# A change to a kernel

A Trainium2 kernel in Tile. Each change is traced through the code before it is run; then its result is given, and at the end why.

## The inputs

From the reference program:

~~~python
D_MODEL = 1024
BATCH = 1
SEQ = 1024
DEPTH = 2
CHUNK = 64
N_META = 16
EPS = 1e-6
GLA_HEADS = 4
GLA_DV = D_MODEL // 2 // GLA_HEADS
GLA_DK = GLA_DV // 2
GLA_LOWRANK = 16
GLA_TAU = 16.0
FOX_DH = 64
FOX_HEADS = D_MODEL // 2 // FOX_DH
Q_BLOCK = 128
FORGET_BIAS_INIT = 4.0
D_FF = 128 * (-(-8 * D_MODEL // (3 * 128)))
CONV_W = 3
GLA_WIDTH = GLA_HEADS * GLA_DV
FOX_WIDTH = FOX_HEADS * FOX_DH
MIX_WIDTH = GLA_WIDTH + FOX_WIDTH
IN_SIZES = (GLA_HEADS * GLA_DK, GLA_HEADS * GLA_DK, GLA_WIDTH, GLA_WIDTH, GLA_LOWRANK,
            FOX_WIDTH, FOX_WIDTH, FOX_WIDTH, FOX_HEADS)
N_IN = sum(IN_SIZES)
kernel_name = "hymba_style_gla_fox_convffn_streaming"
_drawn_inputs = setup_inputs
def setup_inputs(seed: int = 0) -> dict:
    key = jax.random.key(seed)
    ks = jax.random.split(key, 16)
    def nrm(k, shape, scale):
        return jax.random.normal(k, shape, jnp.float32) * scale
    return {
        'x': nrm(ks[0], (BATCH, SEQ, D_MODEL), 1.0),
        'meta_tokens': nrm(ks[1], (N_META, D_MODEL), 1.0),
        'attn_norm': 1.0 + nrm(ks[2], (DEPTH, D_MODEL), 0.02),
        'w_in': nrm(ks[3], (DEPTH, D_MODEL, N_IN), D_MODEL ** -0.5),
        'w_alpha_up': nrm(ks[4], (DEPTH, GLA_LOWRANK, GLA_HEADS * GLA_DK), GLA_LOWRANK ** -0.5),
        'b_alpha': nrm(ks[5], (DEPTH, GLA_HEADS * GLA_DK), 0.1),
        'b_forget': FORGET_BIAS_INIT + nrm(ks[6], (DEPTH, FOX_HEADS), 0.5),
        'gla_norm': 1.0 + nrm(ks[7], (DEPTH, GLA_WIDTH), 0.02),
        'fox_norm': 1.0 + nrm(ks[8], (DEPTH, FOX_WIDTH), 0.02),
        'w_out': nrm(ks[9], (DEPTH, MIX_WIDTH, D_MODEL), MIX_WIDTH ** -0.5),
        'ffn_norm': 1.0 + nrm(ks[10], (DEPTH, D_MODEL), 0.02),
        'w_up': nrm(ks[11], (DEPTH, D_MODEL, 2 * D_FF), D_MODEL ** -0.5),
        'conv_w': nrm(ks[12], (DEPTH, CONV_W, 2 * D_FF), CONV_W ** -0.5),
        'conv_b': nrm(ks[13], (DEPTH, 2 * D_FF), 0.02),
        'w_down': nrm(ks[14], (DEPTH, D_FF, D_MODEL), D_FF ** -0.5),
        'final_norm': 1.0 + nrm(ks[15], (D_MODEL,), 0.02),
    }
def setup_inputs(seed=0):
    import zlib
    import numpy as np
    out = dict(_drawn_inputs(seed))
    spreads = {}
    factors = {'gla_norm': 5.837,
     'fox_norm': 3.224,
     'ffn_norm': 3.241,
     'conv_b': 3.03,
     'final_norm': 2.872}
    for name, (base, spread) in spreads.items():
        noise = np.random.default_rng([zlib.crc32(name.encode()), seed]).standard_normal(out[name].shape)
        drawn = base * np.exp(spread * noise) if base else spread * noise
        out[name] = __import__('jax').numpy.asarray(drawn.astype(out[name].dtype))
    for name, factor in factors.items():
        out[name] = (out[name] * factor).astype(out[name].dtype)
    return out
~~~

## The kernel

This version passes the check below. Parts that the changes do not touch are left out, as marked.

~~~python
from contextlib import ExitStack
import numpy as np
import concourse.bass as bass
import concourse.tile as tile
from concourse import mybir
from concourse._compat import with_exitstack
from concourse.masks import make_identity
F32 = mybir.dt.float32
F32R = mybir.dt.float32r
BF16 = mybir.dt.bfloat16
AF = mybir.ActivationFunctionType
ALU = mybir.AluOpType
AX = mybir.AxisListType
PSUM = bass.MemoryType.PSUM
DRAM = bass.MemoryType.DRAM
D = 1024
SEQ = 1024
DEPTH = 2
META = 16
T = META + SEQ
KD = D // 128
NFF = 22
EPS = 1e-6
BIG = 3.0e38
CH = [(0, 400), (400, 384), (784, 256)]
CH_LAST = [(14, 386), (400, 384), (784, 256)]
# ... lines 27 to 36 stand in the diff
V_AN, V_FN, V_BA, V_CW, V_CB, V_GN, V_XN, V_BF = 0, 8, 16, 18, 150, 194, 198, 202
NV = 203
V_FIN = DEPTH * NV
FGROUPS = [(0, 4), (4, 4), (8, 4), (12, 4), (16, 3), (19, 3)]
NSPLIT = 4
class Slots:
    def __init__(self):
        self.free = []
        self.lent = []
    def add(self, pool, n, prefix):
        ids = [(pool, f"{prefix}{i}") for i in range(n)]
        self.free += ids
        return ids
    def drop(self, ids):
        for i in ids:
            self.free.remove(i)
    def get(self, dtype, name, shape=(128, T), first=()):
        id = next((i for i in self.free if i in first), None) or next(i for i in self.free if i not in self.lent)
        self.free.remove(id)
        pool, tag = id
        t = pool.tile(list(shape), dtype, tag=tag, name=name)
        return Slot(t, id)
    def put(self, *slots):
        for s in slots:
            self.free.append(s.id)
class Slot:
    def __init__(self, t, id):
        self.t, self.id = t, id
    def __getitem__(self, i):
        return self.t[i]
class PsumTags:
    def __init__(self, tags):
        self.tags = tags
    def tile(self, shape, dtype, tag, name):
        pool, bufs = self.tags[tag]
        return pool.tile(shape, dtype, tag=tag, name=name, bufs=bufs)
class Work:
    def __init__(self):
        self.q, self.left, self.boxes, self.debt = [], 0.0, [], 0.0
    def after(self, box):
        i = self.boxes.index(box) + 1
# ... lines 78 to 96 left out
class Kern:
    def __init__(self, ctx, tc, hT0, wm, wd, vec, wau, out):
        self.tc, self.nc, self.ctx = tc, tc.nc, ctx
        self.hT0, self.wm, self.wd, self.wau_d, self.out = hT0, wm, wd, wau, out
# ... lines 101 to 105 left out
        self.ident = c.tile([128, 128], F32, name="ident")
        make_identity(nc, self.ident[:])
# ... lines 108 to 123 left out
    def v(self, lyr, off, i=0, rows=slice(None)):
# ... lines 125 to 165 left out
    def mm3(self, ps, w, x, c0, n, first, last):
        nc = self.nc
        (wh, wl), (xh, xl) = w, x
        nc.tensor.matmul(ps, wh, xh[:, c0:c0 + n], start=first, stop=False)
        nc.tensor.matmul(ps, wl, xh[:, c0:c0 + n], start=False, stop=False)
        nc.tensor.matmul(ps, wh, xl[:, c0:c0 + n], start=False, stop=last)
# ... lines 172 to 175 left out
    def unit(self, pp, box, src, ks, xs, c0, n, evac, before=None):
# ... lines 177 to 180 left out
        if not box.get("ahead"):
            box["ahead"] = True
            nxt = box["work"].after(box)
# ... lines 184 to 186 left out
        ps = pp.tile([128, 512], F32, tag="mm", name="mm")
# ... lines 188 to 194 left out
    def add_tile(self, work, pp, src, xs, chunks, evac, ks=range(KD), w=None, before=None):
        box = {"src": src, "work": work}
        if w is not None:
            box["w"] = w
        work.boxes.append(box)
        for j, (c0, n) in enumerate(chunks):
            work.add(self.unit(pp, box, src, ks, xs, c0, n, evac, (before or {}).get(j)), len(ks) * 3 * mm_us(n))
    def dense3(self, pp, w, xs, chunks, evac):
        pss = [pp.tile([128, 512], F32, tag="mm", name="mm") for _ in chunks]
# ... lines 204 to 208 left out
        for (c0, n), ps in zip(chunks, pss):
            evac(ps[:, :n], c0, n)
    def rsqrt(self, out, v, y0, a, pin=False, scale=1.0):
# ... lines 212 to 218 left out
        nc.vector.scalar_tensor_tensor(out=a, in0=y0, scalar=-0.5 * scale, in1=y0, op0=ALU.mult, op1=ALU.mult)
        nc.vector.tensor_tensor(out=a, in0=a, in1=v, op=ALU.mult)
        nc.vector.scalar_tensor_tensor(out=out, in0=a, scalar=1.5, in1=y0, op0=ALU.add, op1=ALU.mult)
    def norm_begin(self, tp, gain):
        s = self.slots
        return {"x": [(s.get(F32R, f"xh{k}"), s.get(F32R, f"xl{k}")) for k in range(KD)],
                "r": s.get(F32, "r"), "gain": gain, "tp": tp, "done": set(), "fed": set()}
    def norm_feed(self, nm, k, h, c0, n, add=None):
        self.norm_split(nm, k, h, c0, n)
        self.norm_square(nm, h, c0, n, add)
    def norm_split(self, nm, k, h, c0, n):
        nc = self.nc
        if nm["gain"] is not None:
            xh, xl = nm["x"][k]
            nc.scalar.mul(xh[:, c0:c0 + n], h, nm["gain"](k))
            nc.vector.scalar_tensor_tensor(out=xl[:, c0:c0 + n], in0=h, scalar=nm["gain"](k),
                                           in1=xh[:, c0:c0 + n].bitcast(F32), op0=ALU.mult, op1=ALU.subtract)
    def norm_square(self, nm, h, c0, n, add=None):
        nc = self.nc
        first = c0 not in nm["fed"]
        nm["fed"].add(c0)
        acc = nm["r"][:, c0:c0 + n]
        if first:
            nc.scalar.activation(acc, h, AF.Square)
        else:
            sq = nm["tp"].tile([128, 400], F32, tag="sq", name="sq", bufs=2)
            nc.scalar.activation(sq[:, :n], h, AF.Square)
            (add or nc.gpsimd).tensor_tensor(out=acc, in0=acc, in1=sq[:, :n], op=ALU.add)
    def norm_scale(self, nm, pp, c0, n, tag="mm"):
        nc = self.nc
        r = nm["r"][:, c0:c0 + n]
        if c0 not in nm["done"]:
            nm["done"].add(c0)
            ps = pp.tile([128, 512], F32, tag=tag, name="ssq")
            nc.tensor.matmul(ps[:, :n], self.ones[:], r, start=True, stop=True)
            tp = nm["tp"]
            vv = tp.tile([128, 400], F32, tag="vv", name="vv", bufs=1)
            y0 = tp.tile([128, 400], F32, tag="y0", name="y0", bufs=1)
            a = tp.tile([128, 400], F32, tag="ra", name="ra", bufs=1)
            nc.vector.tensor_scalar(out=vv[:, :n], in0=ps[:, :n], scalar1=1.0 / D, scalar2=EPS,
                                    op0=ALU.mult, op1=ALU.add)
            self.rsqrt(r, vv[:, :n], y0[:, :n], a[:, :n], nm.pop("pin", False))
        return r
    def split(self, hi, lo, src, scale=None):
        nc = self.nc
        if scale is None:
            nc.scalar.copy(hi, src)
            nc.vector.tensor_tensor(out=lo, in0=src, in1=hi.bitcast(F32), op=ALU.subtract)
        else:
            nc.scalar.mul(hi, src, scale)
            nc.vector.scalar_tensor_tensor(out=lo, in0=src, scalar=scale, in1=hi.bitcast(F32),
                                           op0=ALU.mult, op1=ALU.subtract)
    def log_sigmoid(self, dst, tmp, x, b, one):
# ... lines 272 to 274 left out
        nc.scalar.activation(tmp, tmp, AF.Ln, bias=one)
        nc.vector.tensor_scalar(out=dst, in0=x, scalar1=b, scalar2=0.0, op0=ALU.add, op1=ALU.min)
        nc.vector.tensor_tensor(out=dst, in0=dst, in1=tmp, op=ALU.subtract)
    def head(self, tiles, pp, nm, feed):
# ... lines 279 to 282 left out
        if feed:
            feed["load"](0)
            feed["split"](0)
        for j, (c0, n) in enumerate(CH):
            for t, (src, evac) in enumerate(tiles):
                if j == 0:
                    pair = [s.get(F32R, "wl", (128, KD, 128)) for _ in range(2)] if t else None
# ... lines 290 to 299 left out
                if feed and t == 2 and j + 1 < len(CH):
                    feed["split"](j + 1)
# ... lines 302 to 318 left out
                if t == (1 if j == 1 else 2):
                    self.norm_scale(nm, pp, c0, n, "tr")
# ... lines 321 to 325 left out
    def gla_products(self, lyr, p, gp, pp, nm, g):
        nc = self.nc
        s = self.slots
        rs = lambda c0, n: self.norm_scale(nm, pp, c0, n)
        g["gk"] = gk = s.get(F32, "gk")
        g["gq"] = gq = s.get(F32, "gq")
        g["gv"] = [s.get(F32, "gv", (128, 8, 128)) for _ in range(2)]
        g["gvm"] = gvm = gp.tile([META, 2, 128], F32, tag="gvm", name="gvm", bufs=2)
        def ev_k(ps, c0, n):
            nc.vector.tensor_tensor(out=gk[:, c0:c0 + n], in0=ps, in1=rs(c0, n), op=ALU.mult)
            if c0 + n == T:
                self.later.append(lambda: self.gla_decay(lyr, p, gp, pp, g))
        def ev_q(ps, c0, n):
            nc.vector.scalar_tensor_tensor(out=gq[:, c0:c0 + n], in0=ps, scalar=0.125, in1=rs(c0, n),
                                           op0=ALU.mult, op1=ALU.mult)
        def ev_v(hh):
            def ev(ps, c0, n):
                vt = gp.tile([128, 400], F32, tag="vt", name="vt", bufs=3)
                nc.vector.tensor_tensor(out=vt[:, :n], in0=ps, in1=rs(c0, n), op=ALU.mult)
                self.later.append(lambda: self.to_natural(pp, vt, c0, n, self.gv_store(g["gv"][hh], gvm, hh)))
            return ev
        W = lambda m: self.wm[lyr, m]
        return [(W(M_GK + p), ev_k), (W(M_GV + 2 * p), ev_v(0)), (W(M_GV + 2 * p + 1), ev_v(1)), (W(M_GQ + p), ev_q)]
    def gv_store(self, gv, gvm, hh):
        nc = self.nc
        def st(t0, nt, src, meta):
            if meta:
                nc.vector.tensor_copy(gvm[:, hh, :], src)
            else:
                nc.scalar.copy(gv[:, t0 - 1:t0 - 1 + nt, :], src)
        return st
    def to_natural(self, pp, src, c0, n, store):
        nc = self.nc
        t0, t1 = CTILES[[c for c, _ in CH].index(c0)]
        tr = pp.tile([128, 4, 128], F32, tag="tr", name="tr")
        off, meta = 0, t0 == 0
        if meta:
            nc.tensor.transpose(tr[0:META, 3, :], src[:, 0:META], self.ident[:])
            off, t0 = META, 1
        for j in range(t1 - t0):
            nc.tensor.transpose(tr[:, j, :], src[:, off + 128 * j:off + 128 * j + 128], self.ident[:])
        store(t0, t1 - t0, tr[:, :t1 - t0, :], False)
        if meta:
            store(0, 1, tr[0:META, 3, :], True)
    def gla_decay(self, lyr, p, gp, pp, g):
# ... lines 371 to 374 left out
        for c0, n in CH:
# ... lines 376 to 380 left out
        nc.vector.tensor_tensor_scan(out=A[:], data0=self.reset[:], data1=B[:], initial=0.0,
                                     op0=ALU.mult, op1=ALU.add)
# ... lines 383 to 391 left out
        nc.vector.tensor_tensor(out=gk[:, :T], in0=gk[:, :T], in1=B[:], op=ALU.mult)
    def gla_steps(self, lyr, p, gp, pp, g, fill):
# ... lines 394 to 397 left out
        for (c0, n), (t0, t1) in zip([(0, META), (META, 384)] + CH[1:], [(0, 1), (1, 4)] + CTILES[1:]):
            nt = t1 - t0
            rows = META if t0 == 0 else 128
            kd = gp.tile([128, 3, 128], F32, tag="kd", name="kd", bufs=2)
            tr = pp.tile([128, 4, 128], F32, tag="tr", name="tr")
            for j in range(nt):
                nc.tensor.transpose(tr[:rows, j, :], gk[:, c0 + 128 * j:c0 + 128 * j + rows], self.ident[:])
            nc.vector.tensor_copy(kd[:rows, :nt, :], tr[:rows, :nt, :])
            fill(0.5)
            chunks = [(0, 0, META, None)] if t0 == 0 else \
                [(j, 64 * b, 64 * b + 64, 2 * (t0 - 1 + j) + b) for j in range(nt) for b in range(2)]
            o = [pp.tile([128, 4, 128], F32, tag=("av", "tr")[hh], name="o") for hh in range(2)]
            us = []
            ub = {}
            for j, r0, r1, c in chunks:
# ... lines 413 to 416 left out
                for hh in range(2):
                    val = gvm[:, hh, :] if t0 == 0 else gv[hh][r0:r1, t0 - 1 + j, :]
# ... lines 419 to 421 left out
            for u, (j, r0, r1, c) in zip(us, chunks):
# ... lines 423 to 425 left out
                else:
                    nc.vector.scalar_tensor_tensor(out=Sn[:], in0=S[:], scalar=dec[:, c:c + 1],
                                                   in1=u, op0=ALU.mult, op1=ALU.add)
                S = Sn
                q0 = c0 + 128 * j + r0
                for hh in range(2):
                    nc.tensor.matmul(o[hh][r0:r1, j, :], gq[64 * hh:64 * hh + 64, q0:q0 + r1 - r0],
                                     S[64 * hh:64 * hh + 64, :], start=True, stop=True)
                fill(0.3)
            ons = []
            for hh in range(2):
                ps = o[hh][:rows, :nt, :]
                sq = gp.tile([128, 3, 128], F32, tag="osq", name="osq")
                nc.scalar.activation(sq[:rows, :nt, :], ps, AF.Square)
                vv = gp.tile([128, 3], F32, tag="ovv", name="ovv", bufs=2)
                nc.vector.tensor_reduce(out=vv[:rows, :nt], in_=sq[:rows, :nt, :], axis=AX.X, op=ALU.add)
                nc.vector.tensor_scalar(out=vv[:rows, :nt], in0=vv[:rows, :nt], scalar1=1.0 / 128,
                                        scalar2=EPS, op0=ALU.mult, op1=ALU.add)
                y0 = gp.tile([128, 3], F32, tag="oy", name="oy", bufs=2)[:rows, :nt]
                a = gp.tile([128, 3], F32, tag="oa", name="oa", bufs=2)[:rows, :nt]
                self.rsqrt(y0, vv[:rows, :nt], y0, a)
                on = gp.tile([128, 3, 128], F32, tag="on", name="on", bufs=2)
                nc.vector.tensor_tensor(out=on[:rows, :nt, :], in0=ps,
                                        in1=y0.unsqueeze(2).to_broadcast([rows, nt, 128]), op=ALU.mult)
                ons.append(on)
            fill(3.0)
            for hh in range(2):
                tr = pp.tile([128, 4, 128], F32, tag="tr", name="tr")
                for j in range(nt):
                    nc.tensor.transpose(tr[:, j, :rows], ons[hh][:rows, j, :], self.ident[:rows, :rows])
                og = gp.tile([128, 384], F32, tag="og", name="og", bufs=2)
                nc.scalar.mul(og[:, :n], tr[:].rearrange("p a b -> p (a b)")[:, :n],
                              self.v(lyr, V_GN, 2 * p + hh))
                nc.gpsimd.dma_start(self.ogd[2 * p + hh][:, c0:c0 + n], og[:, :n])
            fill(0.7)
        self.slots.put(gk, gq, *gv)
    def fox_products(self, lyr, p, work, sp, pp, nm, q):
        nc = self.nc
        s = self.slots
        xs = nm["x"]
        rs = lambda c0, n: nm["r"][:, c0:c0 + n]
# ... lines 467 to 478 stand in the diff
                nc.scalar.copy(qA[e][own, cs], t[own])
                nc.gpsimd.tensor_tensor(out=qA[e][oth, cs], in0=t[own], in1=qA[e][own, cs].bitcast(F32),
# ... lines 481 to 487 stand in the diff
            if c0 + n == T:
                for k in (kA, kL):
# ... lines 490 to 508 stand in the diff
            self.add_tile(work, pp, self.wm[lyr, m], xs, CH_FOX, ev)
    def fox_free(self, q):
        self.slots.put(*q["qA"], *q["kA"], *q["kL"], *q["V"])
# ... lines 512 to 524 stand in the diff
            nc.scalar.activation(y, y, AF.Exp, scale=-1.0)
            nc.vector.tensor_tensor(out=og, in0=x, in1=og, op=ALU.mult)
            nc.vector.scalar_tensor_tensor(out=e, in0=e, scalar=1.0, in1=y, op0=ALU.add, op1=ALU.mult)
            nc.vector.scalar_tensor_tensor(out=y, in0=e, scalar=-2.0, in1=y, op0=ALU.add, op1=ALU.mult)
            to = e if dst is None else dst[:, c0:c0 + n]
# ... lines 530 to 544 stand in the diff
            if c0 >= kend:
                break
            k1 = min(c0 + n, kend)
            n = k1 - c0
            S = pp.tile([128, 512], F32, tag="S", name="S")
            nc.tensor.matmul(S[:rows, :n], q["qA"][e][:, qs], q["kA"][e][:, c0:k1], start=True, stop=False)
            nc.tensor.matmul(S[:rows, :n], q["qA"][e][:, qs], q["kL"][e][:, c0:k1], start=False, stop=True)
            ci = len(Ss)
            nc.vector.tensor_tensor_reduce(out=S[:rows, :n], in0=S[:rows, :n], in1=cb[:rows, c0:k1],
                                           scale=1.0, scalar=(BIG if ci == 0 else m[:rows, ci - 1:ci]),
                                           op0=ALU.add, op1=ALU.min, accum_out=m[:rows, ci:ci + 1])
            Ss.append((S, n))
        nch = len(Ss)
        Ps = []
# ... lines 559 to 567 stand in the diff
        if nch > 1:
            nc.vector.tensor_reduce(out=den, in_=d3[:rows, :nch], axis=AX.X, op=ALU.add)
        return Ps
    def fox_transposes(self, i, ci, P, PT, qoff, pp):
        nc = self.nc
# ... lines 573 to 601 stand in the diff
            nc.scalar.copy(avs[:, e, :width], av[:, :width])
# ... lines 603 to 618 stand in the diff
                                       in1=den[:rows, :nt], op0=ALU.mult, op1=ALU.mult)
        nc.vector.tensor_reduce(out=vv, in_=sq[:rows, :nt], axis=AX.X, op=ALU.add)
        nc.vector.tensor_tensor(out=vv, in0=vv, in1=d2, op=ALU.add)
        fl = (lambda x: x) if nt == 2 else (lambda x: x[:, 0, :])
        self.rsqrt(fl(y0), fl(vv), fl(y0), fl(a), scale=1.0 / 64)
        for ti in range(nt):
            nc.vector.tensor_tensor(out=on[:rows, ti], in0=f[:rows, ti],
                                    in1=y0[:, ti, :].unsqueeze(2).to_broadcast([rows, 2, 64]), op=ALU.mult)
# ... lines 627 to 652 stand in the diff
        def at(slot, kind, f):
            due.setdefault((slot, kind), []).append(f)
        def run(slot, kind):
            for f in due.pop((slot, kind), ()):
                f()
        for n in range(len(steps) + 8):
            if p_next < 5 and n == starts[p_next]:
                work.drain()
                if 0 < p_next < 4:
                    self.fox_free(qs[p_next - 1])
                work = plan(p_next)
                p_next += 1
            fill_us = work.left / max(starts[p_next] - n, 1)
            for kind in ('av0', 'T0'):
                run(n, kind)
            if n < len(steps):
                p, g, e, ti = steps[n]
# ... lines 670 to 683 stand in the diff
                if ti == len(tiles) - 1:
                    st[e] = {}
                with self.tc.high_priority(8):
                    Ps = self.fox_scores(e, i, qs[p], cbs[p][e], st["den"][:rows, ti, e:e + 1], ap, pp)
                if i:
                    self.fox_mask(cbs[p][e], i - 1)
                self.fox_schedule(lyr, at, n, p, e, ti, i, tiles, Ps, st, qs[p], ap, pp, mix3)
            parts = [c for c in "12" if (n, "av" + c) in due or (n, "T" + c) in due]
            work.run(fill_us / (1 + len(parts)))
            run(n, "store")
            run(n, "fold")
            for c in parts:
                run(n, "av" + c)
                run(n, "T" + c)
                work.run(fill_us / (1 + len(parts)))
        work.drain()
# ... lines 700 to 706 stand in the diff
        PT = st[e]
        def T_(ci, P):
# ... lines 709 to 718 stand in the diff
        if ti == len(tiles) - 1:
            PT["nch"] = len(Ps)
        if ti:
            return
# ... lines 723 to 730 stand in the diff
        def fold():
            st["on"] = self.fox_fold(tiles, st["avs"], st["den"], ap, pp)
        def store():
            self.fox_store(lyr, p, tiles, st["on"], ap, pp, mix3() if p == 3 else None)
        for ci in range(PT["nch"]):
# ... lines 736 to 742 stand in the diff
                tc.tile_pool(name=f"aps1{lyr}", bufs=1, space=PSUM, reuse_waits="tile") as pp1, \
                tc.tile_pool(name=f"vm{lyr}", bufs=2, reuse_waits="tile") as self.vmp:
            pp = PsumTags({"mm": (pp2, 2), "S": (pp1, 3), "tr": (pp2, 2), "av": (pp1, 1)})
            qs = [{} for _ in range(4)]
            self.vt_bufs = 3
            with tc.tile_pool(name=f"gla{lyr}", bufs=1, reuse_waits="tile") as gp:
                nm["tp"] = gp
                fd = feed(self.wm[lyr, M_REM])
                self.reset = gp.tile([128, T], BF16, name="reset")
                nc.gpsimd.memset(self.reset[:], 1.0)
                nc.gpsimd.memset(self.reset[:, 0:1], 0.0)
                nc.gpsimd.memset(self.reset[:, META:T].rearrange("p (c t) -> p c t", t=64)[:, :, 0:1], 0.0)
                self.wau = gp.tile([16, DEPTH, 256], F32, name="wau")
                nc.gpsimd.dma_start(self.wau[:], self.wau_d)
                rem = gp.tile([128, T], F32, tag="rem", name="rem")
                lc = gp.tile([128, T], F32, tag="A", name="lc")
                lr = slice(32, 40)
                def ev_rem(ps, c0, n):
                    r = self.norm_scale(nm, pp, c0, n)
                    t = gp.tile([40, 400], F32, tag="rt", name="rt", bufs=2)[:, :n]
                    nc.scalar.copy(t, ps[64:104])
                    nc.vector.tensor_tensor(out=t, in0=ps[0:40], in1=t, op=ALU.add)
                    nc.vector.tensor_tensor(out=t, in0=t, in1=r[0:40], op=ALU.mult)
                    nc.scalar.copy(rem[0:16, c0:c0 + n], t[0:16])
                    self.log_sigmoid(rem[lr, c0:c0 + n], lc[lr, c0:c0 + n], t[lr],
                                     self.v(lyr, V_BF, 0, lr), self.ones[lr, 0:1])
                    if c0 + n == T:
                        nc.vector.tensor_tensor_scan(out=lc[lr, :], data0=self.ones[lr, 0:1].to_broadcast([8, T]),
                                                     data1=rem[lr, :], initial=0.0, op0=ALU.mult, op1=ALU.add)
                        nc.gpsimd.dma_start(self.cd[:], lc[lr, :])
                work = Work()
                add = lambda tiles: [self.add_tile(work, pp, src, nm["x"], CH, ev) for src, ev in tiles]
                g = [{"rem": rem}, {"rem": rem}]
                tiles = [(self.wm[lyr, M_REM], ev_rem)] + self.gla_products(lyr, 0, gp, pp, nm, g[0])
                self.head(tiles[:3], pp, nm, fd)
# ... lines 778 to 780 left out
                work.drain()
                self.flush()
                add(self.gla_products(lyr, 1, gp, pp, nm, g[1]))
                self.gla_steps(lyr, 0, gp, pp, g[0], lambda us: work.run(us * 1.6))
                work.drain()
                self.flush()
                self.fox_products(lyr, 0, work, gp, pp, nm, qs[0])
                self.gla_steps(lyr, 1, gp, pp, g[1], lambda us: work.run(us * 1.3))
                work.drain()
                self.flush()
            self.att, self.vt_bufs = True, 2
            with tc.tile_pool(name=f"att{lyr}", bufs=2, reuse_waits="tile") as ap, \
                    tc.tile_pool(name=f"lent{lyr}", bufs=1, reuse_waits="tile") as lp:
                s.lent = s.add(lp, 2, f"a{lyr}_")
                box = {}
                KORD = (4, 5, 0, 1, 2, 3, 6)
                def plan(p):
# ... lines 798 to 800 left out
                    if p < 3:
                        self.fox_products(lyr, p + 1, w, ap, pp, nm, qs[p + 1])
                        self.gr_products(lyr, p, w, ap, pp, nm)
                    elif p == 3:
                        land = box["land"] = [s.get(F32, f"h{k}") for k in range(KD - 1)]
# ... lines 806 to 808 left out
                    elif p == 4:
                        land = box["land"]
                        for c0, n in reversed(CH):
# ... lines 812 to 815 left out
                        mix = box["mix"] = [(s.get(F32R, f"mh{k}"), s.get(F32R, f"ml{k}")) for k in range(KD)]
                        hT = box["hT"] = land + [s.get(F32, "h7")]
                        ready = self.weights(self.wm[lyr, M_WO])
                        def split(j):
                            c0, n = CH[j]
                            for k in KORD:
                                self.split(mix[k][0][:, c0:c0 + n], mix[k][1][:, c0:c0 + n], land[k][:, c0:c0 + n])
                            for m in range(NSPLIT):
                                nc.gpsimd.dma_start(hT[m][:, c0:c0 + n], hsrc[m][:, c0:c0 + n])
                        split(2)
                        for m in range(NSPLIT):
                            def ev(ps, c0, n, m=m):
                                h = hT[m][:, c0:c0 + n]
                                nc.vector.tensor_tensor(out=h, in0=ps, in1=h, op=ALU.add)
                            first = {} if m else {"w": ready, "before": {0: lambda: split(1), 1: lambda: split(0)}}
                            self.add_tile(w, pp, self.wm[lyr, M_WO + m], mix, chunks[::-1], ev, ks=KORD, **first)
                    return w
                self.fox(lyr, ap, pp, qs, plan, lambda: box["mix"][KD - 1])
# ... lines 834 to 839 left out
    def wout_tiles(self, lyr, mix, hT, pp, chunks, nm):
        nc = self.nc
        def tile_of(m, k0):
            def ev(ps, c0, n):
# ... lines 844 to 846 left out
            return (self.wm[lyr, M_WO + m][:, k0:KD, :],
                    lambda w: self.dense3(pp, w, mix[k0:], chunks, ev))
        return [tile_of(m, KD - 1 if m < NSPLIT else 0)
                for m in sorted(range(KD), key=lambda m: (m % NSPLIT, -m))]
    def ffn_tiles(self, lyr, nm, hT, pp, fp, chunks, dchunks, acts):
# ... lines 852 to 854 left out
        def conv(j, half, w):
# ... lines 856 to 859 left out
            def ev(ps, c0, n):
                nc.vector.tensor_tensor(out=hb[:, 2 + c0:2 + c0 + n], in0=ps,
                                        in1=self.norm_scale(nm, pp, c0, n), op=ALU.mult)
            self.dense3(pp, w, nm["x"], chunks, ev)
            t = s.get(F32, "cv")
# ... lines 865 to 868 left out
            for i in (1, 0):
                nc.vector.scalar_tensor_tensor(out=o, in0=hb[:, i + o0:i + T], scalar=cw(i), in1=o,
                                               op0=ALU.mult, op1=ALU.add)
            return t
        def up_u(j):
            def f(w):
                cur[j] = conv(j, 0, w)
            return (self.wm[lyr, M_UP + 2 * j], f)
        def up_g(j):
            def f(w):
# ... lines 879 to 881 left out
                nc.vector.tensor_tensor(out=uo, in0=uo, in1=go, op=ALU.mult)
                ah, al = s.get(F32R, "ah"), s.get(F32R, "al")
                self.split(ah[:, o0:T], al[:, o0:T], uo)
# ... lines 885 to 892 left out
            return (self.wm[lyr, M_UP + 2 * j + 1], f)
        def down(g0, ng, m):
            def f(w):
                def ev(ps, c0, n):
                    h = hT[m][:, c0:c0 + n]
                    nc.vector.tensor_tensor(out=h, in0=ps, in1=h, op=ALU.add)
                self.dense3(pp, w, [acts[j] for j in range(g0, g0 + ng)], CH_DOWN if o0 else dchunks, ev)
# ... lines 900 to 904 left out
        tiles = ups(0, 4)
# ... lines 906 to 913 left out
    def down_last(self, lyr, hT, pp, dchunks, acts, at_end, es):
# ... lines 915 to 917 left out
        for m in range(KD):
            if m % 2 == 0:
                pair = [s.get(F32R, "wl", (128, 2, 4, 128), es) for _ in range(2)]
# ... lines 921 to 924 left out
        for c0, n in dchunks:
            for m in range(KD):
# ... lines 927 to 935 left out
                elif m == 3 and c0 != dchunks[0][0]:
                    self.norm_scale(nxt, pp, *before)
                    if c0 + n < T:
                        self.final(nxt, hT, pp, *before, pool=4)
            if final and c0 + n == T:
                self.norm_scale(nxt, pp, c0, n)
# ... lines 942 to 948 left out
    def final(self, nm, hT, pp, c0, n, pool=3):
        nc = self.nc
        r = self.norm_scale(nm, pp, c0, n)
# ... lines 952 to 956 left out
        for k in range(KD):
            t = self.slots.get(F32, "ot")
            h = hT[k][:, c0:c0 + n]
            if on_pool[k]:
                nc.gpsimd.tensor_tensor(out=t[:, :n], in0=h, in1=r, op=ALU.mult)
            else:
                nc.vector.scalar_tensor_tensor(out=t[:, :n], in0=h, scalar=gain(k), in1=r, op0=ALU.mult, op1=ALU.mult)
            (nc.scalar if k % 2 else nc.sync).dma_start(self.out[k, :, c0 - META:c0 - META + n], t[:, :n])
            self.slots.put(t)
    def run(self):
        tc, nc, s = self.tc, self.nc, self.slots
        nm = self.norm_begin(None, lambda k: self.v(0, V_AN, k))
        def feed(src):
            land = [s.get(F32, "hin") for _ in range(KD)]
            part = lambda j, k: (land[k][:, CH[j][0]:sum(CH[j])], *CH[j])
            def load(j):
                c0, n = CH[j]
# ... lines 974 to 976 left out
            return {"w": w, "load": load,
                    "split": lambda j: [self.norm_split(nm, k, *part(j, k)) for k in range(KD)],
                    "square": lambda j: [self.norm_square(nm, *part(j, k)) for k in range(KD)],
                    "end": lambda: s.put(*land)}
        hsrc = [self.hT0[k] for k in range(KD)]
        for lyr in range(DEPTH):
            last = lyr == DEPTH - 1
            chunks = CH_LAST if last else CH
            mix, hT = self.attention(lyr, nm, hsrc, chunks, feed)
            with tc.tile_pool(name=f"dps{lyr}", bufs=8, space=PSUM, reuse_waits="tile") as pp, \
                    tc.tile_pool(name=f"dense{lyr}", bufs=1, reuse_waits="tile") as fp:
                ids = s.add(fp, 8, f"e{lyr}_")
# ... lines 989 to 996 left out
                def at_end():
                    s.drop([i for i in s.free if i in ids])
                    if not last:
                        n = self.norm_begin(fp, lambda k: self.v(lyr + 1, V_AN, k))
                    else:
                        n = {"r": s.get(F32, "r"), "gain": None, "tp": fp, "done": set(), "fed": set()}
# ... lines 1003 to 1005 left out
                dch = CH_OUT if last else CH
# ... lines 1007 to 1015 left out
def kernel_body(ctx: ExitStack, tc: tile.TileContext, hT0, wm, wd, vec, wau, out):
    Kern(ctx, tc, hT0, wm, wd, vec, wau, out).run()
def layout(x, meta_tokens, attn_norm, w_in, w_alpha_up, b_alpha, b_forget, gla_norm, fox_norm, w_out,
           ffn_norm, w_up, conv_w, conv_b, w_down, final_norm):
    hT0 = np.concatenate([meta_tokens, x[0]], axis=0).T.reshape(KD, 128, T)
    gq, gk, gv, gr, glr, fq, fk, fv, ff = np.split(w_in, np.cumsum([256, 256, 512, 512, 16, 512, 512, 512]), axis=2)
    zero = lambda n: np.zeros((DEPTH, D, n), w_in.dtype)
    rem = np.concatenate([glr, zero(16), ff, zero(88)], axis=2)
    up = w_up.reshape(DEPTH, D, 2, NFF, 128).transpose(0, 1, 3, 2, 4).reshape(DEPTH, D, 2 * NFF * 128)
    cols = np.concatenate([gk, gq, gv, gr, rem, fq, fk, fv, w_out, up], axis=2)
    wm = cols.reshape(DEPTH, KD, 128, N_M, 128).transpose(0, 3, 2, 1, 4)
# ... lines 1027 to 1038 left out
    return {"hT0": hT0, "wm": wm, "wd": wd, "vec": vec, "wau": wau}
# ... lines 1040 to 1058 left out
~~~

## The check

Each version is built for the chip and then run in the instruction-level simulator with its race detector on. The run must end, and the outputs must be finite and agree with the reference within bounds. A version can fail by a data race, a semaphore race, a deadlock, NaN or inf, wrong values, a read of memory that it has not written, or a refusal by the build. The simulator fills memory that was never written with NaN and refuses most reads of bytes that still belong to an earlier tile. Tile gives a tile its slot at its first write; tiles of one tag take their slots in the order in which the code first writes them, while other ready work may be reordered; a deadlock over slots is found when the kernel is built.

## Change 1, to the kernel above

~~~diff
--- before.py
+++ after.py
@@ -27,10 +27,10 @@
 CH_OUT = [(16, 384), (400, 384), (784, 256)]
 CH_DOWN = [(16, 512), (528, 512)]
 CTILES = [(0, 4), (4, 7), (7, 9)]
-CH_FOX = [(0, 384), (384, 384), (768, 272)]
-NT, SHORT = 8, 16
+FT, NT, LAST = 116, 9, 112
+CH_FOX = [(0, 348), (348, 348), (696, 344)]
+SCORES = [(0, 4 * FT), (4 * FT, 4 * FT), (8 * FT, LAST)]
 P_BUFS = 5
-SCORES = [(0, 512), (512, 512), (1024, SHORT)]
 NSLOT = 33
 M_GK, M_GQ, M_GV, M_GR, M_REM, M_FQ, M_FK, M_FV, M_WO, M_UP = 0, 2, 4, 8, 12, 13, 17, 21, 25, 33
 N_M = M_UP + 2 * NFF
@@ -467,12 +467,12 @@
         q["qA"] = qA = [s.get(F32R, f"qA{e}") for e in range(2)]
         q["kA"] = kA = [s.get(F32R, f"kA{e}") for e in range(2)]
         q["kL"] = kL = [s.get(F32R, f"kL{e}", first=s.lent) for e in range(2)]
-        q["V"] = V = [s.get(F32R, f"V{e}", (128, NT, 2, 64)) for e in range(2)]
-        q["Vm"] = Vm = self.vmp.tile([SHORT, 2, 2, 64], F32R, tag="Vm", name="Vm", bufs=2)
+        q["V"] = V = [s.get(F32R, f"V{e}", (128, 8, 2, 64)) for e in range(2)]
+        q["Vm"] = Vm = self.vmp.tile([LAST, 2, 2, 64], F32R, tag="Vm", name="Vm", bufs=2)
         lo, hi = slice(0, 64), slice(64, 128)
         def ev_q(ps, c0, n):
             cs = slice(c0, c0 + n)
-            t = sp.tile([128, 400], F32, tag="vt", name="qt", bufs=self.vt_bufs)[:, :n]
+            t = sp.tile([128, 400 if self.vt_bufs == 3 else 348], F32, tag="vt", name="qt", bufs=self.vt_bufs)[:, :n]
             nc.vector.scalar_tensor_tensor(out=t, in0=ps, scalar=-0.125, in1=rs(c0, n),
                                            op0=ALU.mult, op1=ALU.mult)
             for e, (own, oth) in enumerate(((lo, hi), (hi, lo))):
@@ -481,7 +481,7 @@
                                         op=ALU.subtract)
         def ev_k(ps, c0, n):
             cs = slice(c0, c0 + n)
-            t = sp.tile([128, 400], F32, tag="vt", name="kt", bufs=self.vt_bufs)[:, :n]
+            t = sp.tile([128, 400 if self.vt_bufs == 3 else 348], F32, tag="vt", name="kt", bufs=self.vt_bufs)[:, :n]
             nc.vector.tensor_tensor(out=t, in0=ps, in1=rs(c0, n), op=ALU.mult)
             nc.scalar.copy(kA[0][:, cs], t)
             nc.gpsimd.tensor_tensor(out=kL[0][:, cs], in0=t, in1=kA[0][:, cs].bitcast(F32), op=ALU.subtract)
@@ -490,19 +490,19 @@
                     for to, x, own in ((k[1], hi, hi), (k[1], lo, hi), (k[0], hi, lo)):
                         nc.sync.dma_start(to[x, :T].bitcast(F32), k[0][own, :T].bitcast(F32))
         def natural(vt, c0, n):
-            nt, t0, short = n // 128, c0 // 128, n % 128
+            t0 = c0 // FT
             tr = pp.tile([128, 4, 128], F32, tag="tr", name="tr")
-            for j in range(nt):
-                nc.tensor.transpose(tr[:, j, :], vt[:, 128 * j:128 * j + 128], self.ident[:])
-            if short:
-                nc.tensor.transpose(tr[0:SHORT, 3, :], vt[:, 128 * nt:n], self.ident[:])
+            for j in range(3):
+                w = self.rows_of(t0 + j)
+                nc.tensor.transpose(tr[:w, j, :], vt[:, FT * j:FT * j + w], self.ident[:])
+            nt = min(3, NT - 1 - t0)
             for e in range(2):
                 d = slice(64 * e, 64 * e + 64)
-                self.split(V[e][:, t0:t0 + nt, 0, :], V[e][:, t0:t0 + nt, 1, :], tr[:, :nt, d])
-                if short:
-                    self.split(Vm[:, e, 0, :], Vm[:, e, 1, :], tr[0:SHORT, 3, d])
+                self.split(V[e][:FT, t0:t0 + nt, 0, :], V[e][:FT, t0:t0 + nt, 1, :], tr[:FT, :nt, d])
+                if nt < 3:
+                    self.split(Vm[:, e, 0, :], Vm[:, e, 1, :], tr[:LAST, 2, d])
         def ev_v(ps, c0, n):
-            vt = sp.tile([128, 400], F32, tag="vt", name="vt", bufs=self.vt_bufs)
+            vt = sp.tile([128, 400 if self.vt_bufs == 3 else 348], F32, tag="vt", name="vt", bufs=self.vt_bufs)
             nc.vector.tensor_tensor(out=vt[:, :n], in0=ps, in1=rs(c0, n), op=ALU.mult)
             self.later.append(lambda: natural(vt, c0, n))
         for m, ev in ((M_FQ + p, ev_q), (M_FK + p, ev_k), (M_FV + p, ev_v)):
@@ -512,13 +512,13 @@
     def gr_products(self, lyr, h, work, ap, pp, nm, dst=None):
         nc = self.nc
         def ev(ps, c0, n):
-            og = ap.tile([128, 400], F32, tag="gog", name="gog", bufs=2)
+            og = ap.tile([128, 348], F32, tag="gog", name="gog", bufs=2)
             nc.sync.dma_start(og[:, :n], self.ogd[h][:, c0:c0 + n])
-            e = ap.tile([128, 400], F32, tag="ge", name="ge", bufs=1)
-            x = ap.tile([128, 400], F32, tag="vt", name="gx", bufs=self.vt_bufs)[:, :n]
-            nc.vector.tensor_tensor(out=x, in0=ps, in1=self.norm_scale(nm, pp, c0, n), op=ALU.mult)
+            e = ap.tile([128, 348], F32, tag="ge", name="ge", bufs=1)
+            x = ap.tile([128, 348], F32, tag="vt", name="gx", bufs=self.vt_bufs)[:, :n]
+            nc.vector.tensor_tensor(out=x, in0=ps, in1=nm["r"][:, c0:c0 + n], op=ALU.mult)
             e, og = e[:, :n], og[:, :n]
-            y = ap.tile([128, 400], F32, tag="gy", name="gy", bufs=1)[:, :n]
+            y = ap.tile([128, 348], F32, tag="gy", name="gy", bufs=1)[:, :n]
             nc.vector.tensor_scalar(out=e, in0=x, scalar1=-87.0, scalar2=None, op0=ALU.max)
             nc.scalar.activation(e, e, AF.Exp, scale=-1.0)
             nc.scalar.activation(y, e, AF.Ln, bias=self.ones[:, 0:1])
@@ -530,15 +530,15 @@
             nc.vector.scalar_tensor_tensor(out=to, in0=y, scalar=-1.0, in1=og, op0=ALU.mult, op1=ALU.mult)
             if dst is None:
                 nc.gpsimd.dma_start(self.mixd[h][:, c0:c0 + n], e)
-        self.add_tile(work, pp, self.wm[lyr, M_GR + h], nm["x"], CH, ev)
+        self.add_tile(work, pp, self.wm[lyr, M_GR + h], nm["x"], CH_FOX, ev)
     @staticmethod
     def rows_of(i):
-        return SHORT if i == NT else 128
+        return LAST if i == NT - 1 else FT
     def fox_scores(self, e, i, q, cb, den, ap, pp):
         nc = self.nc
         rows = self.rows_of(i)
-        qs = slice(128 * i, 128 * i + rows)
-        kend = 128 * i + rows
+        qs = slice(FT * i, FT * i + rows)
+        kend = FT * i + rows
         m = ap.tile([128, 3], F32, tag="m", name="m", bufs=4)
         Ss = []
         for c0, n in SCORES:
@@ -559,9 +559,9 @@
         d3 = den if nch == 1 else ap.tile([128, 3], F32, tag="d3", name="d3", bufs=4)
         for ci, (S, n) in enumerate(Ss):
             if ci < 2:
-                P = ap.tile([128, 512], F32, tag="P", name="P", bufs=P_BUFS)
+                P = ap.tile([128, 4 * FT], F32, tag="P", name="P", bufs=P_BUFS)
             else:
-                P = ap.tile([SHORT, SHORT], F32, tag="Ps", name="Ps", bufs=2)
+                P = ap.tile([LAST, LAST], F32, tag="Ps", name="Ps", bufs=2)
             nc.scalar.activation(P[:rows, :n], S[:rows, :n], AF.Exp, scale=-1.0, bias=m[:rows, nch - 1:nch],
                                  accum_out=(den if nch == 1 else d3[:rows, ci:ci + 1]))
             Ps.append(P)
@@ -573,29 +573,30 @@
         rows = self.rows_of(i)
         id_ = self.ident[:rows, :rows]
         tr = pp.tile([128, 4, 128], F32, tag="tr", name="tr")
+        qs = slice(qoff, qoff + rows)
         if ci == 2:
-            nc.tensor.transpose(tr[:SHORT, 0, :rows], P[:rows, :SHORT], id_)
-            self.split(PT[2][:, 0, :], PT[2][:, 1, :], tr[:SHORT, 0, :rows])
+            nc.tensor.transpose(tr[:LAST, 0, :LAST], P[:LAST, :LAST], id_)
+            self.split(PT[2][:, 0, :], PT[2][:, 1, :], tr[:LAST, 0, :LAST])
             return
-        nt = min(4 * ci + 4, i + 1, NT) - 4 * ci
+        nt = min(4 * ci + 4, i + 1) - 4 * ci
         for j in range(nt):
-            nc.tensor.transpose(tr[:, j, :rows], P[:rows, 128 * j:128 * j + 128], id_)
-        qs = slice(qoff, qoff + rows)
-        self.split(PT[ci][:, :nt, 0, qs], PT[ci][:, :nt, 1, qs], tr[:, :nt, :rows])
+            w = self.rows_of(4 * ci + j)
+            nc.tensor.transpose(tr[:w, j, :rows], P[:rows, FT * j:FT * j + w], id_)
+        self.split(PT[ci][:, :nt, 0, qs], PT[ci][:, :nt, 1, qs], tr[:FT, :nt, :rows])
     def fox_av(self, e, tiles, q, PT, avs, pp, part):
         nc = self.nc
         if part == 0:
             PT["av"] = pp.tile([128, 256], F32, tag="av", name="av")
         av = PT["av"]
         last = tiles[-1]
-        width = self.rows_of(last) * len(tiles)
+        width = FT * (len(tiles) - 1) + self.rows_of(last)
         for t in range(4 * part, min(4 * part + 4, last + 1)):
-            a = 0 if t <= tiles[0] else 128
+            a = 0 if t <= tiles[0] else FT
             for i in range(2):
-                if t == NT:
+                if t == NT - 1:
                     w, x = q["Vm"][:, e, :, :], PT[2][:, i, :]
                 else:
-                    w, x = q["V"][e][:, t, :, :], PT[part][:, t - 4 * part, i, a:width]
+                    w, x = q["V"][e][:FT, t, :, :], PT[part][:, t - 4 * part, i, a:width]
                 nc.tensor.matmul(av[:, a:width], w.rearrange("p a b -> p (a b)"), x,
                                  start=(t == 0 and i == 0), stop=(t == last and i == 1))
         if last < 4 * part + 4:
@@ -603,16 +604,18 @@
     def fox_fold(self, tiles, avs, den, ap, pp):
         nc = self.nc
         nt = len(tiles)
-        rows = self.rows_of(tiles[0])
+        rows = FT
+        last = self.rows_of(tiles[-1])
         fo = pp.tile([128, 2, 2, 2, 64], F32, tag="av", name="fo")
         for ti in range(nt):
             for e in range(2):
-                nc.tensor.transpose(fo[:rows, ti, e].rearrange("p a b -> p (a b)"),
-                                    avs[:, e, rows * ti:rows * ti + rows], self.ident[:])
-        f = ap.tile([128, 2, 2, 64], F32, tag="ff", name="ff", bufs=2)
+                w = self.rows_of(tiles[ti])
+                nc.tensor.transpose(fo[:w, ti, e].rearrange("p a b -> p (a b)"),
+                                    avs[:, e, FT * ti:FT * ti + w], self.ident[:])
+        f = ap.tile([128, 2, 2, 64], F32, tag="ff", name="ff", bufs=1)
         nc.scalar.copy(f[:rows, :nt], fo[:rows, :nt, :, 0])
         nc.vector.tensor_tensor(out=f[:rows, :nt], in0=fo[:rows, :nt, :, 1], in1=f[:rows, :nt], op=ALU.add)
-        on = sq = ap.tile([128, 2, 2, 64], F32, tag="ff", name="fon", bufs=2)
+        on = sq = ap.tile([128, 2, 2, 64], F32, tag="fon", name="fon", bufs=1)
         nc.scalar.activation(sq[:rows, :nt], f[:rows, :nt], AF.Square)
         vv, d2, y0, a = (ap.tile([128, 2, 2], F32, tag=f"f{x}", name=f"f{x}", bufs=2)[:rows, :nt] for x in "vdya")
         nc.vector.scalar_tensor_tensor(out=d2, in0=den[:rows, :nt], scalar=64.0 * EPS,
@@ -627,26 +630,26 @@
         return on
     def fox_store(self, lyr, p, tiles, on, ap, pp, mix):
         nc = self.nc
-        rows = self.rows_of(tiles[0])
-        n = rows * len(tiles)
+        n = FT * (len(tiles) - 1) + self.rows_of(tiles[-1])
         tr = pp.tile([128, 4, 128], F32, tag="tr", name="tr")
         trf = tr[:].rearrange("p a b -> p (a b)")
         for ti in range(len(tiles)):
-            nc.tensor.transpose(trf[:, rows * ti:rows * ti + rows],
-                                on[:rows, ti].rearrange("p a b -> p (a b)"), self.ident[:rows, :rows])
-        c0 = 128 * tiles[0]
+            w = self.rows_of(tiles[ti])
+            nc.tensor.transpose(trf[:, FT * ti:FT * ti + w],
+                                on[:w, ti].rearrange("p a b -> p (a b)"), self.ident[:w, :w])
+        c0 = FT * tiles[0]
         if mix is not None:
             self.split(mix[0][:, c0:c0 + n], mix[1][:, c0:c0 + n], trf[:, :n], self.v(lyr, V_XN, p))
             return
-        st = ap.tile([128, 256], F32, tag="ff", name="fst", bufs=2)
+        st = ap.tile([128, 2 * FT], F32, tag="fst", name="fst", bufs=1)
         nc.scalar.mul(st[:, :n], trf[:, :n], self.v(lyr, V_XN, p))
         nc.gpsimd.dma_start(self.mixd[4 + p][:, c0:c0 + n], st[:, :n])
     def fox(self, lyr, ap, pp, qs, plan, mix3):
         nc = self.nc
-        groups = ((8,), (6, 7), (4, 5), (2, 3), (0, 1))
+        groups = ((7, 8), (5, 6), (3, 4), (1, 2), (0,))
         steps = [(p, g, e, ti) for p in range(4) for g in range(5) for e in range(2)
                  for ti in reversed(range(len(groups[g])))]
-        first = [steps.index((p, 0, 0, 0)) for p in range(4)]
+        first = [steps.index((p, 0, 0, 1)) for p in range(4)]
         starts = [f + 4 for f in first] + [first[3] + 8, len(steps) + 8]
         cbs, state, due = {}, {}, {}
         work, p_next = plan(-1), 0
@@ -670,14 +673,14 @@
                 tiles = groups[g]
                 i = tiles[ti]
                 rows = self.rows_of(i)
-                if g == 0 and e == 0:
+                if g == 0 and e == 0 and ti == 1:
                     if p:
                         self.slots.put(*cbs[p - 1])
                     cbs[p] = [self.slots.get(F32, "cb") for _ in range(2)]
                     for x in range(2):
                         nc.sync.dma_start(cbs[p][x][:, :T],
                                           self.cd[2 * p + x:2 * p + x + 1, :].to_broadcast([128, T]))
-                        self.fox_mask(cbs[p][x], NT)
+                        self.fox_mask(cbs[p][x], NT - 1)
                 if e == 0 and ti == len(tiles) - 1:
                     state[p, g] = {"den": ap.tile([128, 2, 2], F32, tag="den", name="den", bufs=3)}
                 st = state[p, g]
@@ -700,7 +703,7 @@
         self.slots.put(*cbs[3])
         self.fox_free(qs[3])
     def fox_mask(self, cb, i):
-        rows, q0 = self.rows_of(i), 128 * i
+        rows, q0 = self.rows_of(i), FT * i
         x = cb[:rows, q0:q0 + rows]
         self.nc.gpsimd.tensor_tensor(out=x, in0=x, in1=self.mask[:rows, :rows], op=ALU.add)
     def fox_schedule(self, lyr, at, n, p, e, ti, i, tiles, Ps, st, q, ap, pp, mix3):
@@ -709,10 +712,10 @@
             def f():
                 if ti == len(tiles) - 1 and ci == 0:
                     for key in range(2):
-                        PT[key] = ap.tile([128, 4, 2, 256], F32R, tag=f"PT{key}", name=f"PT{key}", bufs=1)
-                    if i == NT:
-                        PT[2] = ap.tile([SHORT, 2, SHORT], F32R, tag="PT2", name="PT2", bufs=1)
-                self.fox_transposes(i, ci, P, PT, 128 * ti, pp)
+                        PT[key] = ap.tile([FT, 4, 2, 2 * FT], F32R, tag=f"PT{key}", name=f"PT{key}", bufs=1)
+                    if i == NT - 1:
+                        PT[2] = ap.tile([LAST, 2, LAST], F32R, tag="PT2", name="PT2", bufs=1)
+                self.fox_transposes(i, ci, P, PT, FT * ti, pp)
             return f
         for ci, P in enumerate(Ps):
             at(n + 2, f"T{ci}", T_(ci, P))
@@ -723,8 +726,8 @@
         def av(ci):
             def f():
                 if e == 0 and ci == 0:
-                    short = tiles[0] == NT
-                    st["avs"] = ap.tile([128, 2, SHORT if short else 256], F32, tag="avS" if short else "avs",
+                    one = len(tiles) == 1
+                    st["avs"] = ap.tile([128, 2, FT if one else 2 * FT], F32, tag="av1" if one else "avs",
                                         name="avs", bufs=1)
                 self.fox_av(e, tiles, q, PT, st["avs"], pp, ci)
             return f
@@ -736,7 +739,7 @@
             at(n + 3, f"av{ci}", av(ci))
         if e == 1:
             at(n + 4, "fold", fold)
-            at(n + (8 if tiles[0] == NT else 6), "store", store)
+            at(n + 6, "store", store)
     def attention(self, lyr, nm, hsrc, chunks, feed):
         tc, nc, s = self.tc, self.nc, self.slots
         with tc.tile_pool(name=f"aps{lyr}", bufs=2, space=PSUM, reuse_waits="tile") as pp2, \
~~~

### Trace

1. The diff, hunk by hunk.
 - Constants: `FT, NT, LAST = 116, 9, 112`; `CH_FOX` becomes 348/348/344; `SCORES` becomes 464/464/112.
 - `fox_products`: shapes of `V`, `Vm` and tag `vt`; `natural` makes three transposes per chunk.
 - `gr_products`: tiles of 348, chunks of `CH_FOX`, scale read straight from `nm["r"]`.
 - `rows_of`, `fox_scores`: offsets in units of 116; `P` and `Ps` shapes.
 - `fox_transposes`, `fox_av`: slices of `tr`, `PT`, `V` and `av`.
 - `fox_fold`: `rows = FT`, transposes of width `w`, tags `ff` and `fon` with one buffer each.
 - `fox_store`: width, new tag `fst`.
 - `fox`: groups `((7, 8), ..., (0,))`, `first`, the `cb` condition.
 - `fox_mask`, `fox_schedule`: offsets, `PT`/`PT2` shapes, tag `av1`, store at `n + 6`.

2. Do the constants cover T = 1040? 8*116 + 112 = 1040. `CH_FOX` ends at 696 + 344 = 1040. `SCORES` ends at 928 + 112 = 1040. Every chunk is at most 464 fp32, inside one 2 KiB bank, which the Trainium skill's PSUM page sets as the limit of one matmul. Closed.

3. `natural`. `t0 = c0 // FT` gives 0, 3, 6. For c0 = 696 the widths are 116, 116, 112 (total 344 = n), and `nt = min(3, 8 - 6)` is 2. `V` gets tiles 6 and 7 from `tr[:FT, :2, d]`, whose rows are all written; `Vm` gets `tr[:LAST, 2, d]`, also written. `V` takes 4096 bytes against 4160 of a slot. `fox_av` reads only `[:FT]` of `V`. Closed.

4. `gr_products`. Could `nm["r"]` be unscaled for some columns? `head` and `ev_rem` call `norm_scale` on the `CH` chunks, and `gla_products` evacuations cover them up to T before the attention phase. Calling `norm_scale` with c0 = 348 would have been wrong, since 348 is not in `done`; the direct read avoids it. `ogd` is written by `CH` pieces and read by `CH_FOX` pieces; both go through the same DRAM objects. Their allocation is left out.

5. Space in the attention pool, bytes per partition. Savings: PT 2*768 = 1536, P 5*192 = 960, `vt` 384, `gog` 384, `ge` and `gy` 384, `avs` 192: 3840. Growth: PT2 768, Ps 768, `fst` 928, `av1` over `avS` 800: 3264. `ff` with two buffers becomes `ff` plus `fon`, no change. Net -576. Closed.

6. Scores. i = 8: rows 112, kend 1040, three chunks. i = 7: rows 116, kend 928, two chunks, since `c0 >= kend` breaks at 928. i = 4: 580, chunks 464 and 116. i = 3: 464, one chunk. i = 0: one chunk of 116. The first mask goes on block 8 at `ti == 1`, then `fox_mask(cbs[p][e], i - 1)` after each tile. Block 7 is masked after i = 8 has read it and before i = 7 reads it. Closed.

7. Transposes and AV. Group (7, 8): i = 8 writes `PT[0]` and `PT[1]` at columns 116:228 and `PT[2]`; i = 7 writes columns 0:116. `width = 116 + 112 = 228`. Parts 0 and 1 read `0:228`, all written; t = 8 reads `PT[2]` (112 by 112) into `av[:, 116:228]`. Group (3, 4): part 1 has t = 4 with a = 116, written by i = 4. Group (0,): width 116. The start flag sits on t = 0 over the whole width. Values agree.

8. Schedule. There are still 18 steps per p, so `first` is 18p. Group 0 has its AV at f+4 and f+6, fold at f+7, store at f+9. `mix3()` needs `plan(4)`, run at `first[3] + 8`; f+9 is later. Freeing `qs[p-1]` at f+4 follows its last AV at f+2. `P` at slot f+2: one left from step f, two from f+1, two new, five in all, equal to `P_BUFS`. `Ps` needs two. `PT2` for e = 1 is first written in T2 at f+4, after `av2` for e = 0 in the same slot.

9. One-buffer `fon`. Group (1, 2) stores at slot n+5, where n is the first step of (0,), and (0,) folds at n+5. `run(n, "store")` stands before `run(n, "fold")`, so the old `on` is read before the new one is written. Closed.

10. `fox_fold` for (7, 8): which rows of `fo` are written? `w = self.rows_of(tiles[ti])` is 116 for ti = 0 and 112 for ti = 1. The transposes write `fo[:w, ti, e]`, so with ti = 1 partitions 0 to 111 only, columns 256:512 of the bank. Then
`nc.scalar.copy(f[:rows, :nt], fo[:rows, :nt, :, 0])`
runs with `rows = FT` = 116 and nt = 2. It reads partitions 112 to 115 of ti = 1. Does anything write these under this `fo`? The tile is new in the line `fo = pp.tile(...)`, and the only writes are the two transposes per ti. The `avs` slice is `FT * ti:FT * ti + w`, 112 columns, so the output has 112 partitions. The `add` that follows reads the same missing rows from `fo[:rows, :nt, :, 1]`.

11. Could the transpose fill the whole quadrant? The Trainium skill (PSUM) says that on the inactive partitions of a written quadrant the bit is set and the data untouched. Rows 112 to 115 lie in quadrant 96-127 but get no data, so they hold older contents: bytes of an earlier tile of tag `av` (the GLA `o`), or never written.

12. Is `last` used to cover the gap? `last = self.rows_of(tiles[-1])` is assigned, and no printed line of `fox_fold` reads it: no memset, no narrower slice. The function is printed whole through the hunk and the lines after it.

13. The same gap in `den`. `fox_scores` gets `st["den"][:rows, ti, e:e + 1]` with rows = 112 for i = 8, and the fold reads `den[:rows, :nt]` with rows = 116. The tile `den` is created without a fill in the printed lines. Rows 112 to 115 at ti = 1 are a second read of unwritten bytes, on the vector engine. `fox_store` uses `on[:w, ti]`, so the junk rows never reach an output; the values are right and only the reads are at fault.

14. Did the former code have this? Its groups never mixed row counts: tile 8 stood alone with 16 rows, so `rows_of(tiles[0])` matched every tile. Putting 7 and 8 together creates the mismatch.

15. Weighing. Indices, space, scheduling and products hold. The certain fault, on every schedule, is the first fold of layer 0, p = 0, group (7, 8): the scalar copy reads four PSUM partitions that this tile never wrote, followed by the `den` read. NaN could follow from those rows, but the refused read comes first. The forecast is a failure as a read of unwritten or foreign bytes.

Verdict before the run: it reads memory that it has not written, or goes out of bounds (chance of passing: 6 in 100).

### Result

The version read memory that it had not written, or went out of bounds.

~~~text
RuntimeError: Attempt to read data for sbuf tensor den_2226 (id: 324) accessed memory that's potentially conflicting with
  - reset_149 (line 754, id: 39)
~~~

## Trying a fix

Step 13 found it: tensor den_2226 (id 324) is that den, read over bytes of reset_149 (line 754, id 39). Step 10's gap must close too. The repair supplies positive den rows and zero avs columns 228 to 231, transposed 116 wide.

~~~diff
--- before.py
+++ after.py
@@ -606,11 +606,9 @@
         nt = len(tiles)
         rows = FT
-        last = self.rows_of(tiles[-1])
         fo = pp.tile([128, 2, 2, 2, 64], F32, tag="av", name="fo")
         for ti in range(nt):
             for e in range(2):
-                w = self.rows_of(tiles[ti])
-                nc.tensor.transpose(fo[:w, ti, e].rearrange("p a b -> p (a b)"),
-                                    avs[:, e, FT * ti:FT * ti + w], self.ident[:])
+                nc.tensor.transpose(fo[:rows, ti, e].rearrange("p a b -> p (a b)"),
+                                    avs[:, e, FT * ti:FT * ti + rows], self.ident[:])
         f = ap.tile([128, 2, 2, 64], F32, tag="ff", name="ff", bufs=1)
         nc.scalar.copy(f[:rows, :nt], fo[:rows, :nt, :, 0])
@@ -684,4 +682,6 @@
                 if e == 0 and ti == len(tiles) - 1:
                     state[p, g] = {"den": ap.tile([128, 2, 2], F32, tag="den", name="den", bufs=3)}
+                    if tiles[-1] == NT - 1:
+                        nc.gpsimd.memset(state[p, g]["den"][:], 1.0)
                 st = state[p, g]
                 if ti == len(tiles) - 1:
@@ -730,4 +730,6 @@
                     st["avs"] = ap.tile([128, 2, FT if one else 2 * FT], F32, tag="av1" if one else "avs",
                                         name="avs", bufs=1)
+                    if tiles[-1] == NT - 1:
+                        self.nc.gpsimd.memset(st["avs"][:, :, FT + LAST:2 * FT], 0.0)
                 self.fox_av(e, tiles, q, PT, st["avs"], pp, ci)
             return f
~~~

Every row and column that the fold of (7, 8) reads now has a writer. The padding gives f = 0 and a positive vv of 64 * EPS, so it stays finite, and fox_store skips it. No tile grows. The new risk is that the memsets become the first writes of den and avs; the last fold on the avs slot stands three slots earlier. A hidden fault elsewhere weighs more. Chance of passing: 83 in 100.

The patched version passed the check.

The run confirms that the fold of (7, 8) finds a writer for all 116 rows, in `den` and through `avs` in `fo`, and that no second fault shows; it was not run on a chip. This is a cure, with no part of the change given up and two fills per head pair added. The hunks were not tested apart, so the run does not show whether the `fo` read alone would be refused. Computing only `d2` per tile, over `rows_of` rows, would move the gap and not close it: the `tensor_tensor` that adds `d2` to `vv` reads it over all 116 rows.

## Why change 1 failed

The rule comes from the check, which refuses most reads of bytes that the reading tile has not had written: for an instruction such as the scalar copy or the `d2` instruction, every row that it names counts, whether or not a result depends on it. Before the change `rows_of(tiles[0])` held for every tile of a group.

On a chip, the junk stays in lanes 112 to 115 through the printed instructions, and `fox_store` takes `on[:w, ti]` with w = 112. The code thus points to an objection by the checker only (not run).

The trace in hindsight. The forecast of a failure was right. Step 13 decided it. Steps 10, 12 and 14 supply the mismatch, and step 14 names what protected the passing kernel.

Step 15 is right that the scalar copy reads four PSUM partitions that its tile never wrote, but it wrongly makes that copy the leading fault, "followed by the `den` read": the reported refusal is on `den`, which step 13 had ranked second. Likely the `d2` instruction, which needs only `den`, ran before that copy.

Step 11 guessed the old owner of the PSUM rows. The message settles only the SBUF one. Step 4 rested on left-out lines for `ogd`, and its "written by `CH` pieces" is not exact: `gla_steps` writes the first piece as (0, 16) and (16, 384). The conclusion of step 5, that the pool does not grow, and the counts of step 8 hold.

To carry over. When a retiling puts tiles of unequal row counts into one batched instruction, compare the rows that each member writes, small statistics such as `den` included, with the single row count that the batch reads.
